# A change to a kernel

A Trainium2 kernel in raw Bass. Each change is traced through the code before it is run; then its result is given, and at the end why.

## The inputs

From the reference program:

~~~python
D_MODEL = 1024
BATCH = 1
SEQ = 512
DEPTH = 1
PLE_DIM = 256
HEAD_DIM = 64
D_CONF = 3 * D_MODEL // 8
D_SHORT = 3 * D_MODEL // 8
D_POOL = D_MODEL - D_CONF - D_SHORT
D_IN = 2 * D_CONF + 3 * D_SHORT + D_POOL
IN_SPLITS = tuple(int(v) for v in np.cumsum([D_CONF, D_CONF, D_SHORT, D_SHORT, D_SHORT]))
CONF_KERNEL = 31
SHORT_KERNEL = 3
POOL_WINDOWS = (2, 4, 8, 16)
N_POOL_GROUPS = len(POOL_WINDOWS)
POOL_GROUP = D_POOL // N_POOL_GROUPS
N_EXPERTS = 32
TOP_K = 4
D_EXPERT = D_MODEL
SWIGLU_LIMIT = 7.0
SWIGLU_ALPHA = 1.702
MOE_BLOCK = 128
LN_EPS = 1e-5
DEEPNORM_ALPHA = float((2 * DEPTH) ** 0.25)
DEEPNORM_BETA = float((8 * DEPTH) ** -0.25)
ATTN_WIDTH = D_MODEL // 2
ATTN_HEADS = 8
ATTN_HEAD_DIM = ATTN_WIDTH // ATTN_HEADS
DILATED_PAIRS = ((128, 1), (512, 4), (2048, 16))
ATTN_BLOCK = 128
ROPE_THETA = 10000.0
HGRN_WIDTH = D_MODEL - ATTN_WIDTH
HGRN_EXPAND = 128
HGRN_HEADS = HGRN_WIDTH // HGRN_EXPAND
HGRN_CHUNK = 16
NORM_EPS = 1e-6
def setup_inputs(seed=0):
    out = dict(first_inputs(seed))
    for name, value in second_inputs(seed + 1).items():
        if name != "x":
            out[name + "_2"] = value
    return out
def setup_inputs(seed=0):
    import zlib
    import numpy as np
    out = dict(_drawn_inputs(seed))
    spreads = {}
    factors = {'conv_a_b': 2.698,
     'ln_a_b': 3.908,
     'router_b': 2.71,
     'b_gate_up': 7.932,
     'b_down': 5.238,
     'norm1_w_2': 4.296,
     'hgrn_norm_w_2': 6.846,
     'norm2_w_2': 13.47,
     'final_norm_w_2': 7.444}
    for name, (base, spread) in spreads.items():
        noise = np.random.default_rng([zlib.crc32(name.encode()), seed]).standard_normal(out[name].shape)
        drawn = base * np.exp(spread * noise) if base else spread * noise
        out[name] = __import__('jax').numpy.asarray(drawn.astype(out[name].dtype))
    for name, factor in factors.items():
        out[name] = (out[name] * factor).astype(out[name].dtype)
    return out
~~~

## The kernel

This version passes the check below. Parts that the changes do not touch are left out, as marked.

~~~python
from contextlib import ExitStack
import numpy as np
import concourse.bass as bass
from concourse import mybir
ALU = mybir.AluOpType
ACT = mybir.ActivationFunctionType
AX = mybir.AxisListType
F32 = mybir.dt.float32
F32R = mybir.dt.float32r
I32 = mybir.dt.int32
U32 = mybir.dt.uint32
P = 128
S = 512
D = 1024
KT = D // P
TT = S // P
# ... lines 17 to 22 left out
E = 32
TOPK = 4
# ... lines 25 to 30 left out
CAP = 96
BLOCKS = (S * TOPK + E * (CAP - 1)) // CAP
TABLE = BLOCKS + 4
LEAST_BLOCKS = -(-S * TOPK // CAP)
MAX_PER_EXPERT = -(-S // CAP)
META = 64
NB_META = 57
META_T = META - 1
META_LAST = META - 2
CHUNKS = 2
ROUNDS = 3
GU_PIECES = 8
PIECES = 12
ORDER = [0, 1, 10, 11, 2, 3, 4, 5, 6, 7, 8, 9]
PLACE = [ORDER.index(i) for i in range(PIECES)]
# ... lines 46 to 66 left out
CH = 4096
# ... lines 68 to 99 left out
    def wait(self, but=0):
        self.eng.wait_ge(self.sem, self.base + self.n - but)
def build(nc, a):
    ctx = ExitStack()
    with ctx:
# ... lines 105 to 109 left out
        with ExitStack() as alias:
            ring_r = [alias.enter_context(nc.sbuf_tensor(f"ring_r{n}", [P, w], F32R)) for n, w in enumerate(parts)]
            room_r = alias.enter_context(nc.sbuf_tensor("room_r", [P, 24576], F32R))
# ... lines 113 to 124 left out
        meta = sb("meta", [1, META], I32)
        small = sb("small", [P, 128])
        bank = [ctx.enter_context(nc.psum_tensor(f"bank{i}", [P, 512], F32)) for i in range(8)]
        def v(at, n):
            return room[:, at:at + n]
        def vr(at, n):
            return room_r[:, at:at + n]
# ... lines 132 to 136 left out
        def pcol(name, n=0):
            return par[:, PAR[name] + n:PAR[name] + n + 1]
        eps_ln, eps_rms = pcol("eps", 0), pcol("eps", 1)
        ident = cst[:, 0:P]
        ones = cst[:, P:2 * P]
        before = cst[:, 2 * P:3 * P]
        xT = v(0, KT * S).rearrange("p (k t) -> p k t", k=KT)
        x_hi = ring_at(5 * CH, KT * S, ring_r).rearrange("p (k t) -> p k t", k=KT)
        x_lo = ring_at(4 * CH, KT * S, ring_r).rearrange("p (k t) -> p k t", k=KT)
# ... lines 146 to 158 left out
        AV, AG, CG, BV, BG, PL = [0, 2, 4], [1, 3, 5], [6, 8, 10], [7, 9, 11], [14, 15, 16], [12, 13]
        mixT = [z[:, j, :] for j in AV + BG + PL]
        SPLIT = [0, 1, 2, 6, 7]
        mixT_hi = {k: vr(n * S, S) for n, k in enumerate(SPLIT)}
        mixT_lo = {k: vr(4096 + (AV + BG + PL)[k] * S, S) for k in SPLIT}
# ... lines 164 to 176 left out
        GT = vr(9216, S)
# ... lines 178 to 180 left out
        gmat = v(10880, TT * E).rearrange("p (i e) -> p i e", i=TT)
        pos = v(11008, TT * E).rearrange("p (i e) -> p i e", i=TT)
        logit = v(11136, TT * E).rearrange("p (i e) -> p i e", i=TT)
# ... lines 184 to 194 stand in the diff
        up_sb = v(5120, 512)
        sig_sb = v(5632, 512)
        act_sb = [v(6144, 512), v(6656, 512)]
        actT_hi = vr(2048, KT * P).rearrange("p (k s) -> p k s", k=KT)
        actT_lo = vr(3072, KT * P).rearrange("p (k s) -> p k s", k=KT)
# ... lines 200 to 202 left out
        w_hi = [vr(at, HW) for at in (20480, 22528, 14336, 9216)]
# ... lines 204 to 218 left out
        metaf = v(7168, META)
# ... lines 220 to 224 left out
        uT_hi = vr(0, KT * S).rearrange("p (k t) -> p k t", k=KT)
# ... lines 226 to 248 left out
        mixed_hi = [vr(15616, S), ring_at(3 * CH + 7 * S, S, ring_r), None, None] + [vr(8192 + k * S, S) for k in range(HG_HEADS)]
        hg_lo, hg_hi = (vr(at, HG_HEADS * S).rearrange("p (h t) -> p h t", h=HG_HEADS) for at in (0, 8192))
# ... lines 251 to 253 left out
        wo2_hi = [[vr(2048 + n * 1024, 2 * S), vr(4096 + n * 2048, 4 * S)] for n in range(2)]
# ... lines 255 to 263 left out
        u2T_hi = vr(0, KT * S).rearrange("p (k t) -> p k t", k=KT)
        u2T_lo = vr(20480, KT * S).rearrange("p (k t) -> p k t", k=KT)
# ... lines 266 to 278 left out
        slot_dram = nc.dram_tensor("slot_rows", (TABLE * CAP, 4), U32).ap()
        names = """xT_in consts_in xtok_in start_in ln_rows_in late_in table_zeroed h_out scattered y_out z_ready z_evac
            pads_ready conv_ready sq_ready mean_ready var_ready std_ready ln_a_ready sgl_ready pool_in_ready
# ... lines 282 to 288 stand in the diff
            hmix_ready sc_ready sc_done e2_ready pn_ready pt_ready pt_evac pv_ready pv_evac o2_ready h3_ready
            u2T_hi u2T_lo f_ready fs_ready f_evac fhi_done flo_done kt_hi kt_lo fd_ready
            out_ready out_written pool_waited dve_steps pool_steps moe_dve lb_ready
# ... lines 292 to 307 left out
        def after(b, s):
            return b * PIECES + (s + 1)
# ... lines 310 to 324 left out
            q = 2 - n
            eng.wait_ge(chunk_in[q], 16 * (PRE_SLOT.count(q) + len(range(q, HALVES, RING2)) + 1))
            return slot(q).rearrange("p (k c) -> p k c", k=KT)
        def bdn_bank(g):
            return bank[3] if g == 6 else bank[5 * (g % 2)]
        def xt_bank(b, q):
            return bank[6 + q] if isinstance(b, int) and b == 0 else bank[q]
        def ffn_used(f):
            return 2 * f + 2 if f < FFN_T else 2 * FFN_T + (f - FFN_T) + 1
        block = ctx.enter_context(nc.Block())
        @block.sync
        def _(sp):
            x_rows = a["xT"].rearrange("p (k t) -> p k t", k=KT)
# ... lines 338 to 348 left out
                  .then_inc(chunk_in[PRE_SLOT[n]], 16)
            sp.wait_ge(s["meta_ready"], 3)
            T = sp.value_load(meta[0:1, META_T:META_T + 1], min_val=LEAST_BLOCKS, max_val=BLOCKS)
# ... lines 352 to 357 stand in the diff
                    elif i == 6:
                        sp.wait_ge(s["plep_ready"], 2 * TT)
                    elif i == 7:
                        sp.wait_ge(s["bdn_ready"], 2 * TT)
                    elif i == 8:
                        sp.wait_ge(s["pleg_ready"], 2 * TT)
                    sp.dma_start(raw_w[i], a["wmoe"][bass.ts(expert, 1), i].rearrange("o p n -> (o p) n"))\
# ... lines 365 to 367 left out
            sp.dma_start(rowvec[:, 0:D], a["rows"][2:3, :].broadcast_to([P, D])).then_inc(s["ln_rows_in"], 16)
            sp.dma_start(rowvec[:, D:2 * D], a["rows"][3:4, :].broadcast_to([P, D])).then_inc(s["ln_rows_in"], 16)
            def more_loads(b):
                with sp.If(b[0] < T):
# ... lines 372 to 374 left out
            with sp.Fori(1, BLOCKS, ROUNDS) as b:
                more_loads([b + q for q in range(ROUNDS)])
            for n in range(HALVES):
                if n < RING2:
                    sp.wait_ge(s["used"], last * PIECES + (PLACE[2 * n + 1] + 1))
# ... lines 380 to 382 left out
                if n == 1:
                    sp.wait_ge(s["y_out"], last * 16)
                    for i in range(TT):
                        sp.dma_start(acc[:, i, :], sum_dram[i * P:(i + 1) * P, :]).then_inc(sum_in[i], 16)
                if n == 2:
                    sp.wait_ge(s["used"], last * PIECES + (PLACE[7] + 1))
                    sp.dma_start(token_row[0:CAP, :], a["tokens"].broadcast_to([CAP, S])).then_inc(s["late_in"], 16)
# ... lines 390 to 394 left out
            for f in range(FFN_HALVES):
                if f == 0:
                    sp.wait_ge(s["vt_ready"], 8)
                elif f == 2:
                    sp.wait_ge(s["sc_done"], HEADS * TT)
                    sp.wait_ge(s["oT_ready"], TT)
                elif f >= FRAW:
                    sp.wait_ge(s["flo_done"], HALVES + WO_PARTS + f - FRAW + 1)
                sp.dma_start(fraw_w[f % FRAW], a["wf"][f]).then_inc(chunk_in[3 + f % FRAW], 16)
                if f == 2 * FRAW:
                    sp.wait_ge(s["o2_ready"], 2 * TT)
                    sp.dma_start(rowvec[:, 0:D], a["rows"][4:5, :].broadcast_to([P, D])).then_inc(s["ln_rows_in"], 16)
# ... lines 407 to 415 left out
        def _(pool):
            step = Steps(pool, s["pool_steps"])
# ... lines 418 to 424 left out
            for i in range(TT):
                pool.wait_ge(s["hn_ready"], TT)
                pool.tensor_tensor(acc[:, i, :], hn[:, i, :], rowvec[:, 0:D], ALU.mult).then_inc(s["h_ready"], 1)
                pool.wait_ge(s["h_ready"], 2 * i + 1)
# ... lines 429 to 439 stand in the diff
                for k in range(TOPK):
                    c = i * TOPK + k
                    pool.indirect_dma_start(slot_dram, bass.IndirectOffsetOnAxis(ap=dest[:, c:c + 1], axis=0),
# ... lines 443 to 448 left out
            T = pool.value_load(meta[0:1, META_T:META_T + 1], min_val=LEAST_BLOCKS, max_val=BLOCKS)
            def wait_counted(name, value):
                pool.wait_ge(s[name], value)
                pool.sem_inc(s["pool_waited"], 1)
            def gather(b):
                pool.tensor_copy(idx_tok[0:CAP, :], places[0:CAP, bass.ds(b, 1), 1]).then_inc(s["tok_kept"], 1)
                wait_counted("tok_kept", b + 1)
# ... lines 456 to 463 stand in the diff
            def rows_out(b):
                wait_counted("y_copied", b * 2 + 2)
                wait_counted("idx_kept", b * 2 + 2)
                pool.indirect_dma_start(sum_dram, bass.IndirectOffsetOnAxis(ap=idx_row[0:CAP, :], axis=0),
                                        y_sb[0:CAP, :], None, bounds_check=S + CAP - 1, compute_op=ALU.add)\
# ... lines 469 to 488 stand in the diff
            pool.wait_ge(s["sum_begun"], 16 * TT)
            def more_pool(b):
                with pool.If(b[0] < T):
# ... lines 492 to 494 left out
            with pool.Fori(1, BLOCKS, ROUNDS) as b:
# ... lines 496 to 508 left out
        def _(act):
# ... lines 510 to 515 left out
            act.dma_start(rb[:, :], a["rb"].broadcast_to([P, E])).then_inc(s["consts_in"], 16)
            act.dma_start(eiota[:, :], a["eiota"].broadcast_to([P, E])).then_inc(s["consts_in"], 16)
            act.dma_start(pairs[:, :].bitcast(I32), a["pairs"]).then_inc(s["consts_in"], 16)
            act.dma_start(blockid[:, :], a["blockid"].broadcast_to([P, META])).then_inc(s["consts_in"], 16)
            def z_hi(c):
                chunk(act, c)
                act.activation(zw_hi[c], zw_raw[c], ACT.Copy).then_inc(s["zhi_done"], 1)
            act.wait_ge(s["xT_in"], 32)
            act.activation(x_hi[:, 0:KT // 2, :], xT[:, 0:KT // 2, :], ACT.Copy).then_inc(s["zhi_done"], 1)
            act.activation(x_hi[:, KT // 2:KT, :], xT[:, KT // 2:KT, :], ACT.Copy).then_inc(s["zhi_done"], 1)
            z_hi(1)
            for j in range(17):
# ... lines 528 to 531 left out
                act.activation(dst, bank[j % 4][:, :], ACT.Sigmoid if j in AG else ACT.Copy).then_inc(s["z_evac"], 1)
# ... lines 533 to 538 left out
            for rows in WO_ROWS:
                for n in range(2):
                    chunk(act, 5 + n)
                    act.activation(wo_hi[n][:, rows], wo_raw[n][:, rows], ACT.Copy).then_inc(s["zhi_done"], 1)
            def mix_hi(k):
                act.activation(mixT_hi[k], mixT[k], ACT.Copy).then_inc(s["zhi_done"], 1)
# ... lines 545 to 548 left out
            act.activation(rs_a, bank[5][:, :], ACT.Sqrt, bias=eps_ln, scale=1.0 / C_CONF).then_inc(s["std_ready"], 1)
            for i in range(2):
                act.wait_ge(s["pool_out_ready"], i + 1)
                act.activation(z[:, PL[i], :], bank[6 + i][:, :], ACT.Copy, scale=pcol("pool_scale", i))\
# ... lines 553 to 562 left out
            for i in range(TT):
                act.wait_ge(s["v1_ready"], i + 1)
                act.activation(rstd[:, i:i + 1], mva[:, i, 1:2], ACT.Sqrt, bias=eps_ln).then_inc(s["s1_ready"], 1)
# ... lines 566 to 568 left out
            for k in range(0, KT, 2):
                act.wait_ge(s["hnT_ready"], k + 1)
                act.activation(hT[:, k, :], bank[k][:, :], ACT.Identity, bias=pcol("ln1_b", k), scale=pcol("ln1_g", k))\
                   .then_inc(s["hT_done_a"], 1)
            act.wait_ge(s["router_ready"], 1)
            act.activation(lgT[0:E, :], bank[0][0:E, :], ACT.Copy).then_inc(s["lgT_ready"], 1)
            act.wait_ge(s["e_ready"], 1)
            act.activation(gate[:, :, :], gate[:, :, :], ACT.Exp).then_inc(s["e_ready"], 1)
            def split_hi(b, s_, first=False, end=None):
                landed(act, b, s_)
                if end is not None:
                    act.wait_ge(s["used"], after(end, PIECES + s_ - 4))
# ... lines 581 to 587 stand in the diff
                    act.wait_ge(s["used"], s_ - 3)
                elif s_ == 6:
                    act.wait_ge(s["plep_ready"], 2 * TT)
                elif s_ == 7:
                    act.wait_ge(s["bdn_ready"], 2 * TT)
                act.activation(w_hi[s_ % PAIRS], raw_w[ORDER[s_]], ACT.Copy)\
                   .then_inc(s["hi_done"], counted(first or end is not None, s_))
            def ple_gate(g):
# ... lines 596 to 600 left out
                act.activation(pproj[g % 4], bank[3 + g % 2][:, :], ACT.Copy).then_inc(s["ple_parts"], 1)
            act.wait_ge(s["h_ready"], 2 * TT)
            act.wait_ge(s["hnT_ready"], KT)
            def gathered_hi(b):
                act.wait_ge(s["xt_ready"], b + 1)
                for q in range(2):
                    ins = act.activation(xT_hi[:, 4 * q:4 * q + 4, 0:CAP],
                                         xt_bank(b, q)[:, 0:4 * CAP].rearrange("p (k s) -> p k s", k=4), ACT.Copy)
                ins.then_inc(s["x_hi"], 1)
            for g in range(2 * TT):
# ... lines 611 to 614 left out
                if g == 2 * TT - 2:
                    split_hi(0, 0, True)
                if g == 2:
                    act.wait_ge(s["gT_ready"], 1)
                    act.activation(GT, bank[6][:, :], ACT.Copy).then_inc(s["GT_ready"], 1)
# ... lines 620 to 628 stand in the diff
            def sigmoids(b, c):
                act.wait_ge(s["gate_done"], b * CHUNKS + (c + 1))
                act.activation(sig_sb[0:CAP, :], bank[2 * c][0:CAP, :], ACT.Sigmoid, scale=SW_ALPHA)\
                   .then_inc(s["sig_done"], 1)
            def turned_hi(b, c):
                act.wait_ge(s["turned"], b * CHUNKS + (c + 1))
# ... lines 635 to 640 stand in the diff
                for n in range(2):
                    act.activation(y_sb[0:CAP, n * 512:(n + 1) * 512], bank[6 + n][0:CAP, :], ACT.Copy,
                                   scale=gate_cur[0:CAP, :]).then_inc(s["y_copied"], 1)
            def first_chunk(b, first=False):
                sigmoids(b, 0)
                split_hi(b, 9, first)
                split_hi(b, 10, first)
# ... lines 648 to 654 stand in the diff
                half_in(act, h)
                act.activation(p_hi[h % RING2], p_raw[h % RING2], ACT.Copy).then_inc(s["fhi_done"], 1)
            def block_act(b):
                split_hi(b, 0)
# ... lines 659 to 667 stand in the diff
                first_chunk(b)
            def rest_act(b):
                sigmoids(last, 1)
                split_hi(b, 2, end=last)
                turned_hi(last, 1)
                split_hi(b, 3, end=last)
                half_hi(0)
                half_hi(1)
                outputs(last)
            def more_act(b):
                with act.If(b[0] < T):
# ... lines 679 to 681 left out
            with act.Fori(1, BLOCKS + 1, ROUNDS) as b:
                with act.If(b <= T):
                    more_act([b + q for q in range(ROUNDS)])
                    with act.If(T < b + ROUNDS):
                        rest_act(T)
            def deviation(i):
                act.wait_ge(s["v1_ready"], TT + i + 1)
                act.activation(rstd[:, i:i + 1], mva[:, i, 1:2], ACT.Sqrt, bias=eps_ln).then_inc(s["s2_ready"], 1)
            def mean_square(i):
# ... lines 691 to 693 left out
                act.activation(rstd[:, 4 + i:5 + i], rstd[:, 4 + i:5 + i], ACT.Sqrt, bias=eps_rms, scale=1.0 / D)\
                   .then_inc(s["ss_ready"], 1)
            def normed(i):
                act.wait_ge(s["x2_ready"], X2_ROOT[i])
                act.activation(un[:, i, :], h2[:, i, :], ACT.Copy, scale=rstd[:, 4 + i:5 + i]).then_inc(s["un_ready"], 1)
# ... lines 699 to 708 left out
            for k in range(KT):
                act.wait_ge(s["unT_ready"], k + 1)
                act.activation(uT_hi[:, k, :], bank[k][:, :], ACT.Copy, scale=pcol("norm1", k)).then_inc(s["uT_done_a"], 1)
# ... lines 712 to 714 left out
            for j in range(20):
# ... lines 716 to 722 left out
                else:
# ... lines 724 to 726 left out
                    act.activation(raw[:, m % 2, :], bank[j % 2][:, :], ACT.Copy).then_inc(s["p_evac"], 1)
# ... lines 728 to 739 left out
            def probs_out(u):
# ... lines 741 to 744 left out
                act.activation(pTa[i], bank[2 + u % 2][:, 0:(i + 1) * P], ACT.Copy).then_inc(s["pt_evac"], 1)
# ... lines 746 to 766 left out
            def wo_part_hi(q, n):
                out_rows(act, n)
                act.activation(wo2_hi[n][q], wo2_raw[n][:, wo_rows[q]], ACT.Copy).then_inc(s["fhi_done"], 1)
            def head_pair_hi(k):
                act.wait_ge(s["pv_evac"], 2 * k + 2)
                act.activation(mixed_hi[k], mixed[k], ACT.Copy).then_inc(s["fhi_done"], 1)
# ... lines 773 to 798 left out
            act.activation(hms, hms, ACT.Sqrt, bias=eps_rms, scale=1.0 / P).then_inc(s["ostd_ready"], 1)
# ... lines 800 to 804 left out
            for j in range(TT):
                act.wait_ge(s["hmix_ready"], j + 1)
                act.activation(hg_hi[:, :, j * P:(j + 1) * P], mix_hg[:, :, j * P:(j + 1) * P], ACT.Copy).then_inc(s["fhi_done"], 1)
            def ffn_hi(f):
# ... lines 809 to 813 left out
                act.activation(f_hi[f % FPAIRS], fraw_w[f % FRAW], ACT.Copy).then_inc(s["fhi_done"], 1)
            def tile_hi(k):
# ... lines 816 to 818 left out
                act.activation(kt_hi[:, k % 4, :], fact[:, k, :], ACT.Copy).then_inc(s["kt_hi"], 1)
# ... lines 820 to 826 left out
            for k in range(KT):
                act.wait_ge(s["unT_ready"], KT + k + 1)
                act.activation(u2T_hi[:, k, :], bank[k][:, :], ACT.Copy, scale=pcol("norm2", k)).then_inc(s["u2T_hi"], 1)
# ... lines 830 to 860 left out
        def _(pe):
# ... lines 862 to 872 left out
            def first_tile(j, ks):
                for k in ks:
                    ins = pe.matmul(bank[j][:, :], w0[:, j // 2, k, j % 2 * P:(j % 2 + 1) * P], xT[:, k, :], start=(k == 0), stop=(k == KT - 1),
                                    skip_group_check=True)
# ... lines 877 to 906 left out
            accumulate(bank[4][:, :], [(ones, z[:, t, :]) for t in AV]).then_inc(s["asum_ready"], 1)
# ... lines 908 to 913 left out
            accumulate(bank[5][:, :], [(ones, z[:, t, :]) for t in AG]).then_inc(s["var_ready"], 1)
# ... lines 915 to 948 left out
            for k in range(KT):
                hn_turn(TT - 1, k).then_inc(s["hnT_ready"], 1)
            for k in range(KT):
                pe.wait_ge(s["hT_done_v"] if k % 2 else s["hT_done_a"], k // 2 + 1)
                ins = pe.matmul(bank[0][0:E, :], rw[:, k, :], hT[:, k, :], start=(k == 0), stop=(k == KT - 1),
                                skip_group_check=True)
# ... lines 955 to 991 left out
            def gathered(b):
                pe.wait_ge(s["rows_in"], b * 16 + 16)
# ... lines 994 to 997 left out
            def bias_down(g):
                i, n = divmod(g, 2)
                if g >= 2:
                    pe.wait_ge(s["bdn_done"], g - 1)
# ... lines 1002 to 1011 left out
            for g in range(4, 2 * TT):
# ... lines 1013 to 1018 left out
                    gathered(0)
                bias_down(2 * g - 8)
                bias_down(2 * g - 7)
# ... lines 1022 to 1039 stand in the diff
                pe.wait_ge(s["lo_done"], after(b, s_))
                hi, lo = (w.rearrange("p (k h n) -> p k h n", k=2, h=2) for w in (w_hi[s_ % PAIRS], w_lo[i]))
                for q in range(2):
                    k = 2 * at + q
                    for h in range(2):
                        ins = product(bank[2 * c + h][:, :], xT_hi[:, k, :], xT_lo[:, k, :],
                                      hi[:, q, h, :], lo[:, q, h, :], False, k == KT - 1)
                        if k == KT - 1 and h == 0:
                            ins.then_inc(s["gate_done"], 1)
                ins.then_inc(s["used"], counted(first, s_))
            def down(b, s_, edge=False):
                i = ORDER[s_]
                d = i - GU_PIECES
                pe.wait_ge(s["lo_done"], after(b, s_))
                hi, lo = (w.rearrange("p (r c) -> p r c", r=2) for w in (w_hi[s_ % PAIRS], w_lo[i]))
# ... lines 1055 to 1060 left out
                ins.then_inc(s["used"], counted(edge, s_))
            def rest_of_down(b, last=False):
                pe.wait_ge(s["act_lo"], b * CHUNKS)
                down(b, 2, last)
# ... lines 1065 to 1072 stand in the diff
                    rest_of_down(b)
                gate_up(b, 4)
                gate_up(b, 5)
# ... lines 1076 to 1082 stand in the diff
                gate_up(b, 8)
                gate_up(b, 9)
                gathered(b + 1)
                if not first:
                    pe.wait_ge(s["y_copied"], b * 2)
                pe.wait_ge(s["act_lo"], b * CHUNKS + 1)
                down(b, 10)
                down(b, 11)
                turn(b, 1)
            block_pe(0, True)
            def sum_begun(i):
                pe.wait_ge(sum_in[i], 16)
                for n in range(2):
                    pe.matmul(bank[2 * i + n][:, :], ident, acc[:, i, n * 512:(n + 1) * 512], start=True, stop=False,
                              skip_group_check=True)
            def sum_ended(i):
                for n in range(2):
                    ins = pe.matmul(bank[2 * i + n][:, :], token_sel[0:CAP, i * P:(i + 1) * P],
                                    y_sb[0:CAP, n * 512:(n + 1) * 512], start=False, stop=True, skip_group_check=True)
# ... lines 1102 to 1111 left out
            def more_pe(b):
                with pe.If(b[0] < T):
                    block_pe(b[0], False)
                    if b[1:]:
                        more_pe(b[1:])
            with pe.Fori(1, BLOCKS + 1, ROUNDS) as b:
                with pe.If(b <= T):
                    more_pe([b + q for q in range(ROUNDS)])
                    with pe.If(T < b + ROUNDS):
# ... lines 1121 to 1127 stand in the diff
                for k in range(KT):
                    ins = pe.transpose(bank[k][:, i * P:(i + 1) * P], un[:, i, k * P:(k + 1) * P], ident)
                    if i == TT - 1:
                        ins.then_inc(s["unT_ready"], 1)
            def p_tile(j):
# ... lines 1133 to 1136 left out
                elif 6 <= j < 10:
                    pe.wait_ge(s["hsig_ready"], j - 1)
                elif 10 <= j < 14:
                    pe.wait_ge(s["p_evac_v"], j - 5)
                elif j >= 14:
# ... lines 1142 to 1337 left out
        def _(dve):
            step = Steps(dve, s["dve_steps"])
            def z_lo(c):
                dve.wait_ge(s["zhi_done"], 2 + c)
                dve.tensor_tensor(zw_lo[c], zw_raw[c], zw_hi[c].bitcast(F32), ALU.subtract).then_inc(s["zlo_done"], 1)
# ... lines 1343 to 1353 left out
            def conv(i):
# ... lines 1355 to 1365 left out
                dve.scalar_tensor_tensor(o[0], o[0], pcol("conv_a_b", i), o[1], ALU.add, ALU.add).then_inc(s["conv_ready"], 1)
# ... lines 1367 to 1388 left out
            for i in range(NC_T):
                dve.tensor_tensor(z[:, AV[i], :], z[:, AV[i], :], mu_a, ALU.subtract).then_inc(s["mean_ready"], 1)
            for i in range(2):
# ... lines 1392 to 1401 left out
                dve.tensor_tensor(dst, dst, src[:, POOL_PAD:PP], ALU.subtract).then_inc(s["pool_in_ready"], 1)
# ... lines 1403 to 1406 left out
            def mix_lo(k, ready):
                dve.wait_ge(s["zhi_done"], ready)
                dve.tensor_tensor(mixT_lo[k], mixT[k], mixT_hi[k].bitcast(F32), ALU.subtract).then_inc(s["zlo_done"], 1)
# ... lines 1410 to 1449 left out
            for k in range(1, KT, 2):
                dve.wait_ge(s["hnT_ready"], k + 1)
# ... lines 1452 to 1462 left out
            dve.tensor_reduce(mask, oh.rearrange("p i k e -> p i e k"), AX.X, ALU.add).then_inc(s["mask_ready"], 1)
# ... lines 1464 to 1468 left out
            step(dve.tensor_tensor(gate[:, :, :], gate[:, :, :], gsum[:, :].unsqueeze(2).broadcast_to([P, TT, TOPK]),
# ... lines 1470 to 1472 left out
            step(dve.tensor_tensor(ohw, oh, gate[:, :, :].unsqueeze(3).broadcast_to([P, TT, TOPK, E]), ALU.mult))
            dve.tensor_reduce(gmat, ohw.rearrange("p i k e -> p i e k"), AX.X, ALU.add).then_inc(s["gm_ready"], 1)
            dve.wait_ge(s["gm_ready"], 1)
            dve.wait_ge(s["mix_ready"], 2 * TT)
            dve.tensor_copy(gates, gmat.unsqueeze(2).broadcast_to([P, TT, 4, E])).then_inc(s["gm_ready"], 1)
# ... lines 1478 to 1481 left out
            for m in range(1, MAX_PER_EXPERT):
                step(dve.scalar_tensor_tensor(nblk, count, float(m * CAP), nblk, ALU.is_gt, ALU.add))
            step(dve.tensor_tensor_scan(end, ones[:, 0:E], nblk, 0.0, ALU.mult, ALU.add))
            step(dve.tensor_tensor(first_slot, end, nblk, ALU.subtract))
            step(dve.tensor_scalar(first_slot, first_slot, float(CAP), None, ALU.mult))
            step(dve.tensor_tensor(pos, bank[5][:, 0:TT * E].rearrange("p (i e) -> p i e", i=TT),
                                   first_slot.unsqueeze(1).broadcast_to([P, TT, E]), ALU.add))
            dve.wait_ge(s["gm_ready"], 1)
            step(dve.tensor_tensor(ohw, oh, pos.unsqueeze(2).broadcast_to([P, TT, TOPK, E]), ALU.mult))
            step(dve.tensor_reduce(destf[:, :].rearrange("p (i k) -> p i k", i=TT), ohw, AX.X, ALU.add))
            whole = small[:, 0:TT * TOPK]
            step(dve.tensor_scalar(whole, destf[:, :], 1.0 / CAP, 0.5 / CAP - 0.5, ALU.mult, ALU.add))
            step(dve.tensor_scalar(whole, whole, 12582912.0, None, ALU.add))
            step(dve.tensor_scalar(whole, whole, 12582912.0, None, ALU.subtract))
            step(dve.tensor_scalar(whole, whole, float(1 - CAP * TABLE), None, ALU.mult))
            step(dve.scalar_tensor_tensor(destf[:, :], destf[:, :], float(TABLE), whole, ALU.mult, ALU.add))
            dve.tensor_copy(dest[:, :], destf[:, :]).then_inc(s["dest_ready"], 1)
            be = cmp_be.rearrange("p (b e) -> p b e", e=E)
            step(dve.tensor_tensor(be, end.unsqueeze(1).broadcast_to([P, NB_META, E]),
# ... lines 1501 to 1507 stand in the diff
               .then_inc(s["meta_ready"], 1)
            dve.tensor_copy(meta[0:1, META_T:META], end[0:1, E - 1:E]).then_inc(s["meta_ready"], 1)
            dve.wait_ge(s["bdn_parts"], 1)
            dve.tensor_tensor(bdn_parts[2 * E:P, :], bdn[2 * E:P, :], bdn_parts[2 * E:P, :].bitcast(F32), ALU.subtract)\
               .then_inc(s["bdn_parts"], 1)
            dve.wait_ge(s["GT_ready"], 1)
# ... lines 1514 to 1522 stand in the diff
                dve.tensor_tensor(w_lo[i], raw_w[i], w_hi[s_ % PAIRS].bitcast(F32), ALU.subtract)\
                   .then_inc(s["lo_done"], counted(edge, s_))
            dve.wait_ge(s["h_out"], 16 * TT)
            def gathered_lo(b):
                dve.wait_ge(s["x_hi"], b + 1)
                for q in range(2):
                    ins = dve.tensor_tensor(xT_lo[:, 4 * q:4 * q + 4, 0:CAP],
                                            xt_bank(b, q)[:, 0:4 * CAP].rearrange("p (k s) -> p k s", k=4),
                                            xT_hi[:, 4 * q:4 * q + 4, 0:CAP].bitcast(F32), ALU.subtract)
                ins.then_inc(s["x_lo"], 1)
            def gated(g):
# ... lines 1534 to 1539 left out
                step(dve.scalar_tensor_tensor(part, part, ALPHA, plet, ALU.mult, ALU.add))
            def biased(g):
                part = acc[:, g // 2, g % 2 * 512:(g % 2 + 1) * 512]
                dve.wait_ge(s["bdn_ready"], g + 1)
                dve.tensor_tensor(part, part, bdn_bank(g)[:, :], ALU.add).then_inc(s["bdn_done"], 1)
# ... lines 1545 to 1555 left out
            T = dve.value_load(meta[0:1, META_T:META_T + 1], min_val=LEAST_BLOCKS, max_val=BLOCKS)
            last = dve.value_load(meta[0:1, META_LAST:META_LAST + 1], min_val=LEAST_BLOCKS - 1, max_val=BLOCKS - 1)
            def turned_lo(b, c):
                dve.wait_ge(s["act_hi"], b * CHUNKS + (c + 1))
                dve.tensor_tensor(actT_lo[:, 4 * c:4 * c + 4, 0:CAP],
                                  bank[4 + c][:, 0:4 * CAP].rearrange("p (k s) -> p k s", k=4),
                                  actT_hi[:, 4 * c:4 * c + 4, 0:CAP].bitcast(F32), ALU.subtract)\
                   .then_inc(s["act_lo"], 1)
            def activations(b, c):
                own = Steps(dve, s["moe_dve"], b * (2 * CHUNKS) + 2 * c)
                up, sig = up_sb[0:CAP, :], sig_sb[0:CAP, :]
                dve.wait_ge(s["used"], after(b, 5 + 4 * c))
                own.mark(dve.tensor_scalar(up, bank[2 * c + 1][0:CAP, :], 1.0 - LIMIT, 1.0 + LIMIT, ALU.max, ALU.min))
                dve.wait_ge(s["sig_done"], b * CHUNKS + (c + 1))
                own(dve.tensor_tensor(sig, bank[2 * c][0:CAP, :], sig, ALU.mult))
                dve.scalar_tensor_tensor(act_sb[c][0:CAP, :], sig, TOP_GATE, up, ALU.min, ALU.mult)\
                   .then_inc(s["act_ready"], 1)
# ... lines 1573 to 1640 left out
            dve.wait_ge(s["idx_kept"], T * 2)
# ... lines 1642 to 1657 left out
            for k in range(KT):
                dve.wait_ge(s["uT_done_a"], k + 1)
                dve.scalar_tensor_tensor(uT_lo[k], bank[k][:, :], pcol("norm1", k), uT_hi[:, k, :].bitcast(F32),
                                         ALU.mult, ALU.subtract).then_inc(s["uT_done_v"], 1)
# ... lines 1662 to 1667 left out
            dve.tensor_tensor(e1, l1, top, ALU.subtract).then_inc(s["lb_ready"], 1)
# ... lines 1669 to 1689 left out
            def rotate(m):
# ... lines 1691 to 1696 left out
                dve.tensor_tensor(qkT[:, m, :], qkT[:, m, :], swp[:, m % 2, :], ALU.add).then_inc(s["rot_done"], 1)
# ... lines 1698 to 1741 left out
            def masked(u):
# ... lines 1743 to 1745 left out
                dve.tensor_tensor_reduce(sc[i], bank[u % 2][:, 0:w], madd[:, S - w:S], -SCALE, -NEG * 4,
                                         ALU.add, ALU.min, att_s[:, i:i + 1]).then_inc(s["sc_done"], 1)
# ... lines 1748 to 1757 left out
            def head_pair_lo(k, part):
                dve.wait_ge(s["fhi_done"], HALVES + part)
                dve.tensor_tensor(mixed_lo[k], mixed[k], mixed_hi[k].bitcast(F32), ALU.subtract).then_inc(s["flo_done"], 1)
# ... lines 1761 to 1805 left out
            for i in range(TT):
                for n in range(2):
# ... lines 1808 to 1810 left out
                    dve.tensor_tensor(part, part, bank[g][:, :], ALU.add).then_inc(s["h3_ready"], 1)
# ... lines 1812 to 1814 left out
            for k in range(KT):
                dve.wait_ge(s["u2T_hi"], k + 1)
                dve.scalar_tensor_tensor(u2T_lo[:, k, :], bank[k][:, :], pcol("norm2", k), u2T_hi[:, k, :].bitcast(F32),
                                         ALU.mult, ALU.subtract).then_inc(s["u2T_lo"], 1)
# ... lines 1819 to 1834 left out
            def added(i, n):
                part = h2[:, i, n * 512:(n + 1) * 512]
                dve.tensor_tensor(part, part, bank[2 * i + n][:, :], ALU.add).then_inc(s["h3_ready"], 1)
# ... lines 1838 to 1851 left out
            dve.tensor_scalar(rstd[:, 1:2], rstd[:, 0:1], 1.0 / D, NORM_EPS, ALU.mult, ALU.add).then_inc(s["h3_ready"], 1)
# ... lines 1853 to 1890 left out
def kernel(**inputs):
# ... lines 1892 to 1934 left out
         np.tile(np.array([[LN_EPS, NORM_EPS]], np.float32), (P, 1)), c.pop("expert")], axis=1)
# ... lines 1936 to 1946 left out
    bgu = np.zeros((P, 4 * 512), np.float32)
# ... lines 1948 to 1960 left out
~~~

## The check

Each version is built for the chip and then run in the instruction-level simulator with its race detector on. The run must end, and the outputs must be finite and agree with the reference within bounds. A version can fail by a data race, a semaphore race, a deadlock, NaN or inf, wrong values, a read of memory that it has not written, or a refusal by the build. The simulator fills memory that was never written with NaN and refuses most reads of bytes that still belong to an earlier tile.

## Change 1, to the kernel above

~~~diff
--- before.py
+++ after.py
@@ -184,11 +184,9 @@
         cmp_be = v(4096, NB_META * E)
         plet = v(6656, S)
         lgT = v(6016, S)
-        braw = v(20480, 4 * 512)
-        bias_tab = vr(12288, 4 * 512)
-        sel_cur = vr(7680, P)
+        bias_wide = v(12288, 4 * 512)
+        bias_row = v(4096, 4 * 512)[CAP:CAP + 1, :]
         spare_cols = vr(0, 4 * KT * P).rearrange("p (k s) -> p k s", k=4 * KT)[:, :, CAP:P]
-        sel_all = v(7808, NB_META)
         xg = v(4096, D)
         xT_hi = vr(0, KT * P).rearrange("p (k s) -> p k s", k=KT)
         xT_lo = vr(1024, KT * P).rearrange("p (k s) -> p k s", k=KT)
@@ -282,7 +280,7 @@
             pool_ready short_ready zhi_done zlo_done lgT_ready pool_out_ready mixT_ready mix_ready mix_evac v1_ready s1_ready hn_ready hT_done_a
             hT_done_v hnT_ready h_ready router_ready mask_ready pos_ready e_ready meta_ready dest_ready
             gm_ready gT_ready GT_ready bdn_parts pleg_ready plep_ready ple_parts ple_evac bdn_ready bdn_done idx_in sum_begun
-            idx_kept tok_kept rows_in bias_in bias_one bias_hi bias_split sel_ready hi_done lo_done used gate_done
+            idx_kept tok_kept rows_in bias_in bias_spread seeded hi_done lo_done used gate_done
             sig_done act_ready xt_ready x_hi x_lo turned act_hi act_lo y_copied row_sel_ready sums_ready c2_in s2_ready x2_ready ss_ready
             un_ready unT_ready uT_done_a uT_done_v p_ready p_evac hsig_ready rot_done fK_ready lv_ready lv_upd
             lv_copied asum_ready p_evac_v vt_ready vt_evac o_ready o_evac ostd_ready on_ready oT_ready
@@ -352,6 +350,9 @@
             last = sp.value_load(meta[0:1, META_LAST:META_LAST + 1], min_val=LEAST_BLOCKS - 1, max_val=BLOCKS - 1)
             def block_loads(b, first):
                 expert = sp.value_load(meta[0:1, bass.ts(b, 1)], min_val=0, max_val=E - 1)
+                if not first:
+                    sp.wait_ge(s["bias_spread"], b)
+                sp.dma_start(bias_row, a["bgu"][bass.ts(expert, 1), :]).then_inc(s["bias_in"], 16)
                 for i in range(PIECES):
                     if not first:
                         sp.wait_ge(s["used"], after(b, PLACE[i]) if i >= 10 else after(b - 1, PLACE[i]))
@@ -429,11 +430,6 @@
                 pool.tensor_tensor(acc[:, i, :], acc[:, i, :], rowvec[:, D:2 * D], ALU.add).then_inc(s["h_ready"], 1)
                 pool.wait_ge(s["h_ready"], 2 * i + 2)
                 pool.dma_start(h_dram[i * P:(i + 1) * P, :], acc[:, i, :]).then_inc(s["h_out"], 16)
-            pool.wait_ge(s["hnT_ready"], KT)
-            pool.dma_start(braw, a["bgu"]).then_inc(s["bias_in"], 16)
-            pool.wait_ge(s["bias_in"], 16)
-            up_bias = braw.rearrange("p (c h n) -> p c h n", c=CHUNKS, h=2)[0:2 * E, :, 1, :]
-            pool.tensor_scalar(up_bias, up_bias, 1.0, None, ALU.add).then_inc(s["bias_one"], 1)
             pool.wait_ge(s["table_zeroed"], 16)
             pool.wait_ge(s["dest_ready"], 1)
             for i in range(TT):
@@ -456,8 +452,11 @@
                 pool.indirect_dma_start(xg[0:CAP, :], None, h_dram,
                                         bass.IndirectOffsetOnAxis(ap=idx_tok[0:CAP, :], axis=0))\
                     .then_inc(s["rows_in"], 16)
-            def select(b):
-                pool.tensor_copy(sel_cur, sel_all[:, bass.ds(b, 1)].broadcast_to([P, P])).then_inc(s["sel_ready"], 1)
+            def spread_bias(b, first):
+                wait_counted("bias_in", b * 16 + 16)
+                if not first:
+                    wait_counted("seeded", b * CHUNKS)
+                pool.partition_broadcast(bias_wide, bias_row).then_inc(s["bias_spread"], 1)
             def keep_rows(b):
                 pool.tensor_copy(idx_row[0:CAP, :], places[0:CAP, bass.ds(b, 1), 0]).then_inc(s["idx_kept"], 1)
                 pool.tensor_copy(gate_cur[0:CAP, :], places[0:CAP, bass.ds(b, 1), 2].bitcast(F32)).then_inc(s["idx_kept"], 1)
@@ -469,20 +468,22 @@
                     .then_inc(s["y_out"], 16)
             def block_pool(b, first):
                 wait_counted("rows_in", b * 16 + 16)
+                if not first:
+                    spread_bias(b, first)
                 wait_counted("xt_ready", b + 1)
                 gather(b + 1)
                 if not first:
                     rows_out(b - 1)
                     wait_counted("y_out", b * 16)
                 keep_rows(b)
-                wait_counted("used", after(b, PLACE[4]))
-                select(b + 1)
             gather(0)
             for i in range(TT):
                 if i == TT - 1:
                     pool.wait_ge(s["pleg_ready"], 2 * TT)
                     step(pool.memset(spare_cols.bitcast(F32), 0.0))
-                    select(0)
+                if i == 0:
+                    wait_counted("rows_in", 16)
+                    spread_bias(0, True)
                 pool.wait_ge(s["bdn_done"], 2 * i + 2)
                 pool.dma_start(sum_dram[i * P:(i + 1) * P, :], acc[:, i, :]).then_inc(s["sum_begun"], 16)
             block_pool(0, True)
@@ -581,7 +582,7 @@
                 elif not first or s_ >= 8:
                     act.wait_ge(s["used"], after(b, s_ - 4))
                 elif s_ == 0:
-                    act.wait_ge(s["bias_split"], 1)
+                    pass
                 elif s_ == 1:
                     act.wait_ge(s["ple_evac"], 2 * TT)
                 elif s_ in (4, 5):
@@ -620,9 +621,6 @@
                 if g == 0:
                     act.wait_ge(s["late_in"], 32)
                     act.activation(bdn_parts, bdn, ACT.Copy).then_inc(s["bdn_parts"], 1)
-                if g == 1:
-                    act.wait_ge(s["bias_one"], 1)
-                    act.activation(bias_tab, braw, ACT.Copy).then_inc(s["bias_hi"], 1)
             act.wait_ge(s["meta_ready"], 3)
             T = act.value_load(meta[0:1, META_T:META_T + 1], min_val=LEAST_BLOCKS, max_val=BLOCKS)
             last = act.value_load(meta[0:1, META_LAST:META_LAST + 1], min_val=LEAST_BLOCKS - 1, max_val=BLOCKS - 1)
@@ -635,6 +633,20 @@
                 act.activation(actT_hi[:, 4 * c:4 * c + 4, 0:CAP],
                                bank[4 + c][:, 0:4 * CAP].rearrange("p (k s) -> p k s", k=4), ACT.Copy)\
                    .then_inc(s["act_hi"], 1)
+            def seeds(b, c, first=False):
+                if c == 0:
+                    act.wait_ge(s["bias_spread"], b + 1)
+                    if first:
+                        act.wait_ge(s["bdn_done"], 2 * TT)
+                    else:
+                        act.wait_ge(s["x_lo"], b + 1)
+                elif not first:
+                    act.wait_ge(s["act_ready"], b * CHUNKS)
+                for h in range(2):
+                    q = 2 * c + h
+                    ins = act.activation(bank[q][:, :], bias_wide[:, q * 512:(q + 1) * 512], ACT.Identity if h else ACT.Copy,
+                                         **(dict(bias=ones[:, 0:1]) if h else {}))
+                ins.then_inc(s["seeded"], 1)
             def outputs(b):
                 act.wait_ge(s["used"], after(b + 1, 3))
                 act.wait_ge(s["idx_kept"], b * 2 + 2)
@@ -648,7 +660,10 @@
                 turned_hi(b, 0)
                 split_hi(b, 11, first)
             split_hi(0, 1, True)
-            for s_ in range(4, 9):
+            seeds(0, 0, True)
+            split_hi(0, 4, True)
+            seeds(0, 1, True)
+            for s_ in range(5, 9):
                 split_hi(0, s_, True)
             first_chunk(0, True)
             def half_hi(h):
@@ -659,9 +674,12 @@
                 sigmoids(b - 1, 1)
                 gathered_hi(b)
                 split_hi(b, 1)
+                seeds(b, 0)
                 split_hi(b, 2)
                 turned_hi(b - 1, 1)
-                for s_ in range(3, 8):
+                split_hi(b, 3)
+                seeds(b, 1)
+                for s_ in range(4, 8):
                     split_hi(b, s_)
                 outputs(b - 1)
                 split_hi(b, 8)
@@ -1022,18 +1040,12 @@
             pe.wait_ge(s["meta_ready"], 3)
             T = pe.value_load(meta[0:1, META_T:META_T + 1], min_val=LEAST_BLOCKS, max_val=BLOCKS)
             pe.wait_ge(s["ple_parts"], 2 * TT - 1)
-            pe.wait_ge(s["bias_split"], 1)
             def turn(b, c):
                 pe.wait_ge(s["act_ready"], b * CHUNKS + (c + 1))
                 for r in range(4):
                     ins = pe.transpose(bank[4 + c][:, r * CAP:(r + 1) * CAP],
                                        act_sb[c][0:CAP, r * P:(r + 1) * P], ident[0:CAP, 0:CAP])
                 ins.then_inc(s["turned"], 1)
-            def biases(c):
-                for h in range(2):
-                    q = 2 * c + h
-                    pe.matmul(bank[q][:, :], sel_cur, bias_tab[:, q * 512:(q + 1) * 512], start=True, stop=False,
-                              skip_group_check=True)
             def gate_up(b, s_, first=False):
                 i = ORDER[s_]
                 c, at = divmod(i, 4)
@@ -1065,8 +1077,7 @@
                 down(b, 3)
             def block_pe(b, first):
                 pe.wait_ge(s["x_lo"], b + 1)
-                pe.wait_ge(s["sel_ready"], b + 1)
-                biases(0)
+                pe.wait_ge(s["seeded"], b * CHUNKS + 1)
                 gate_up(b, 0, first)
                 gate_up(b, 1, first)
                 if not first:
@@ -1076,7 +1087,7 @@
                 if first:
                     pe.wait_ge(s["ple_parts"], 2 * TT)
                     pe.wait_ge(s["bdn_done"], 2 * TT)
-                biases(1)
+                pe.wait_ge(s["seeded"], b * CHUNKS + 2)
                 gate_up(b, 6)
                 gate_up(b, 7)
                 turn(b, 0)
@@ -1121,7 +1132,6 @@
                         sum_begun(0)
                         rest_of_down(T, True)
                         token_sums(T)
-            pe.wait_ge(s["sel_ready"], T + 1)
             pe.wait_ge(s["x2_ready"], X2_FIRST[TT - 1])
             for i in range(TT):
                 pe.wait_ge(s["un_ready"], i + 1)
@@ -1501,7 +1511,6 @@
                                    blockid[:, 0:NB_META].unsqueeze(2).broadcast_to([P, NB_META, E]), ALU.is_le))
             step(dve.tensor_reduce(metaf[:, 0:NB_META], be, AX.X, ALU.add))
             step(dve.tensor_scalar(metaf[:, 0:NB_META], metaf[:, 0:NB_META], float(E - 1), None, ALU.min))
-            step(dve.tensor_scalar(sel_all, metaf[:, 0:NB_META], pcol("expert"), None, ALU.is_equal))
             dve.tensor_copy(meta[0:1, 0:NB_META], metaf[0:1, 0:NB_META]).then_inc(s["meta_ready"], 1)
             step(dve.tensor_scalar(metaf[0:1, META_LAST:META_LAST + 1], end[0:1, E - 1:E], -1.0, None, ALU.add))
             dve.tensor_copy(meta[0:1, META_LAST:META_LAST + 1], metaf[0:1, META_LAST:META_LAST + 1])\
@@ -1514,9 +1523,6 @@
             for r in (1, 3):
                 rows = slice(r * E, (r + 1) * E)
                 dve.tensor_tensor(GT[rows, :], bank[6][rows, :], GT[rows, :].bitcast(F32), ALU.subtract).then_inc(s["GT_ready"], 1)
-            dve.wait_ge(s["bias_hi"], 1)
-            dve.tensor_tensor(bias_tab[E:2 * E, :], braw[E:2 * E, :], bias_tab[E:2 * E, :].bitcast(F32), ALU.subtract)\
-               .then_inc(s["bias_split"], 1)
             def split_lo(b, s_, edge=False):
                 i = ORDER[s_]
                 dve.wait_ge(s["hi_done"], after(b, s_))
~~~

### Trace

1. The diff in order.
 - Layout: `braw`, `bias_tab`, `sel_cur`, `sel_all` go. `bias_wide` (room 12288..14335) and `bias_row` (partition 96, room 4096..6143) come.
 - Semaphores: `bias_one`, `bias_hi`, `bias_split`, `sel_ready` go. `bias_spread` and `seeded` come.
 - SP: one row of `bgu` per block goes into `bias_row`.
 - Pool: the table load, +1 and `select` go. `spread_bias` broadcasts the row to 128 partitions.
 - ACT: `s_ == 0` no longer waits; the `bias_tab` copy goes; `seeds` writes banks 0/1 (c=0) and 2/3 (c=1).
 - PE: the `biases(c)` matmuls with `start=True` go, replaced by waits on `seeded`.
 - DVE: `sel_all` and the low part of `bias_tab` go.

2. Does `bias_row` share bytes with live tiles? Columns 4096..6143 overlap `xg`, `up_sb` and `sig_sb`, but their printed uses take rows `0:CAP` = 0..95, and the row is partition 96. `lgT` is used on rows 0:32. `cmp_be` covers 4096..5919 on all rows; its last printed read is the reduce into `metaf`, before `meta_ready` reaches 3, and SP waits for 3. These overlaps are closed on the printed lines.

3. Counts for the new row. Block 0: SP adds 16, Pool waits `bias_in` 16, then `bias_spread` becomes 1. Block 1: SP waits `bias_spread` 1 before overwriting the row; Pool waits 32 and `seeded` 2, so both seeds of block 0 have read `bias_wide`. Block b: SP waits b, Pool waits 16b+16 and 2b. At the end there is no load for block T, and `block_pool(b)` spreads only for b itself. The counts match.

4. Operands. `partition_broadcast` runs on Pool and touches SBUF only. Its source begins at partition 96; the Trainium skill does not give a start rule for it. The seed is a ScalarE write of fp32 into PSUM, which is a legal 4-byte write. `bias=ones[:, 0:1]` is a [P,1] operand, and Identity gives bias + 1 for the up half (q = 1 and 3), matching the removed `tensor_scalar(... 1.0 ...)` on `h` = 1.

5. Who orders the seed against other users of the banks? For b ≥ 1, c=0: banks 0 and 1 hold the transposed gather. ACT itself read them in `gathered_hi(b)`, and DVE's read is closed by `x_lo` b+1. For c=1: ACT read bank 2 in `sigmoids(b - 1, 1)`, DVE read banks 2 and 3 before `act_ready` 2b, and the seed waits for that. PE starts after `seeded` 2b+1 and 2b+2. For block 0, `bdn_done` 8 covers the bias reads of banks 0, 3 and 5. No bank conflict is visible.

6. Can the waits close a ring? In block 0 ACT runs splits 0 and 1, then waits for `bdn_done` 8. PE issues `bias_down` up to 7 before `block_pe`, and Pool's spread at i = 0 stands before its first `bdn_done` wait. DVE's order of `biased` against the first `split_lo` calls lies in lines 1545 to 1555, left out. If `biased(7)` stood after `split_lo(0, 4)`, ACT would wait on itself through DVE; the printed lines do not show that. For a middle block, `x_lo` b+1 comes from DVE after `x_hi` b+1, which ACT issued before `seeds(b, 0)`. `seeded` 2b for the spread comes from the previous block. No ring is printed.

7. What does the removed `w_hi[0]` wait protect? It held the write of room 20480..22527 until `braw` was consumed. `braw` no longer exists, and ACT still waits `hnT_ready` KT earlier. The removed wait served only the removed buffer.

8. How does the first gate matmul treat the seed? `gate_up` calls `product(bank[2 * c + h][:, :], ..., False, k == KT - 1)`, so the start flag is false on the first product too. Before the change, `biases(c)` issued `start=True` over 512 columns: it cleared the written-bits and set them on every column, and the products added. The PSUM page of the Trainium skill says that ScalarE writes neither set nor clear the bits, and that a matmul without the flag adds where the bit is set and overwrites where it is clear. Adding therefore depends on the bits left by the last TensorE instructions.

9. Which instructions are those for banks 0 and 1 at b = 1? `xt_bank(1, q)` is `bank[q]`, so `gathered(1)`, issued by `block_pe(0, True)` after `gate_up(0, 9)`, turns eight 128-column pieces of `xg` into banks 0 and 1. The readers take `[:, 0:4 * CAP]`, four pieces of 96 columns, 0..383. The bodies in lines 994 to 997 are left out, so the flag of each transpose is to be settled otherwise.

10. Could no transpose there carry the start flag? Banks 0 and 1 had just been accumulated over 512 columns by block 0's gate products, so their bits were set everywhere. An fp32 transpose without the flag would add the gate sums to xT, and the kernel that passes would be wrong. So at least the first transpose in each bank starts a group, and that clears the bits of the whole 2 KiB bank in the quadrants it writes. Only columns within 0..383 can be set afterwards; if every piece carries the flag, only the last one, 96 columns, stays set. Columns 384..511 are clear in either case.

11. Does anything set them before the products? After `gathered(b + 1)`, PE runs `down` 10 and 11, then `turn(b, 1)` into bank 5. Next is `block_pe(b + 1)`, which waits for `x_lo` and `seeded` and goes to `gate_up(b + 1, 0)`. `down` supplies the y result that `outputs` reads in banks 6 and 7. Nothing full-width reaches banks 0 and 1. The first product at columns 384..511 overwrites the ACT seed; later ones add to the product.

12. What is lost? Gate bias for at least 128 of 512 columns of chunk 0, and for the up half of the same columns both the bias and the +1. Up loses its 1 in (up + 1) and the clamp `1.0 - LIMIT..1.0 + LIMIT` is off centre. This happens for every block from 1 to T-1, with T at least 22. `b_gate_up` is scaled by 7.932, so the loss is large. All values stay finite. Banks 2 and 3 in steady blocks keep full-width bits from the previous products, so their seeds survive.

13. Weighing. The lost seeds occur on every schedule. The order of `biased` in hidden lines, and the partition-96 source of the broadcast, remain lesser risks that nothing printed confirms. The forecast is a run that ends with finite but wrong values.

Verdict before the run: it gives wrong values (chance of passing: 4 in 100).

### Result

The version failed with a data race.

~~~text
RaceCondition: Single-core race (core 0)
READ(room_r) without proper synchronization with prior op WRITE(room_r) which is Pool instruction #47, but this READ is only synchronized with Pool instructions through #43.
Prior Instruction I-797 :  PL Memset wait:S[pleg_ready]>=8 out=[dt.float32@room_r_set+96:[[24576, 128], [128, 32], [1, 32]]] mode=Const constant=0  update:S[pool_steps]++1
Current Instruction I-3096 :  PE Matmult wait:S[lo_done]>=1 out=[dt.float32@bank0_set:[[512, 128], [1, 512]]] in=[dt.float32r@room_r_set+20480:[[24576, 128], [1, 512]], dt.float32r@room_r_set:[[24576, 128], [1, 128]]] start_tensor_calc=False stop_tensor_calc=False tile_size=(128, 128) tile_position=(0, 0) 
~~~

## Trying a fix

The message pairs Pool instruction #47, the memset of `spare_cols` (I-797, from room column 96), with a PE matmul (I-3096) reading 128 columns from column 0 of the room. PE is ordered only after Pool #43. Before the change `select(0)` stood behind the memset and PE waited for `sel_ready`. The change removed that path, and `spread_bias(0, True)` runs at i = 0, ahead of the memset at i = 3, so `bias_spread` and `seeded` do not cover it. Spreading after the memset restores the order through existing waits. Steps 8 to 12 show a second fault that must be mended: banks 0 and 1 lack set bits on columns 384 to 511. PE can set all bits after `x_lo`, before ACT seeds; block 0 is given this for banks 2 and 3 also.

~~~diff
--- before.py
+++ after.py
@@ -281,5 +281,5 @@
             hT_done_v hnT_ready h_ready router_ready mask_ready pos_ready e_ready meta_ready dest_ready
             gm_ready gT_ready GT_ready bdn_parts pleg_ready plep_ready ple_parts ple_evac bdn_ready bdn_done idx_in sum_begun
-            idx_kept tok_kept rows_in bias_in bias_spread seeded hi_done lo_done used gate_done
+            idx_kept tok_kept rows_in bias_in bias_spread opened seeded hi_done lo_done used gate_done
             sig_done act_ready xt_ready x_hi x_lo turned act_hi act_lo y_copied row_sel_ready sums_ready c2_in s2_ready x2_ready ss_ready
             un_ready unT_ready uT_done_a uT_done_v p_ready p_evac hsig_ready rot_done fK_ready lv_ready lv_upd
@@ -482,5 +482,4 @@
                     pool.wait_ge(s["pleg_ready"], 2 * TT)
                     step(pool.memset(spare_cols.bitcast(F32), 0.0))
-                if i == 0:
                     wait_counted("rows_in", 16)
                     spread_bias(0, True)
@@ -637,4 +636,5 @@
                 if c == 0:
                     act.wait_ge(s["bias_spread"], b + 1)
+                    act.wait_ge(s["opened"], b + 1)
                     if first:
                         act.wait_ge(s["bdn_done"], 2 * TT)
@@ -1047,4 +1047,10 @@
                                        act_sb[c][0:CAP, r * P:(r + 1) * P], ident[0:CAP, 0:CAP])
                 ins.then_inc(s["turned"], 1)
+            def open_banks(banks):
+                for q in banks:
+                    for r in range(4):
+                        ins = pe.matmul(bank[q][:, r * P:(r + 1) * P], ident, ident, start=(r == 0), stop=False,
+                                        skip_group_check=True)
+                ins.then_inc(s["opened"], 1)
             def gate_up(b, s_, first=False):
                 i = ORDER[s_]
@@ -1078,4 +1084,8 @@
             def block_pe(b, first):
                 pe.wait_ge(s["x_lo"], b + 1)
+                if first:
+                    pe.wait_ge(s["ple_parts"], 2 * TT)
+                    pe.wait_ge(s["bdn_done"], 2 * TT)
+                open_banks(range(4 if first else 2))
                 pe.wait_ge(s["seeded"], b * CHUNKS + 1)
                 gate_up(b, 0, first)
~~~

The memset now precedes `bias_spread` 1, then `seeded` 1, then PE's first product. The `ident` matmuls start each bank once and set the bits on all 512 columns; ACT then replaces their data, and the products add to the seed. `opened` rises once per block, matching b + 1. The new wait could close a ring if DVE, in left-out lines, finished `activations(b - 1, 1)` only after `split_lo(b, 2)`; the ACT order makes that unlikely. Hidden users of `pool_waited` and other lost orders of the removed waits weigh more. Chance of passing: 62 in 100.

The patched version passed the check.

The run confirms the order and ends with right values; it was not run on a chip. The patch cures both faults, but the spread and `bank` openings were tested only together. The first spread now waits for the memset, and block 0's openings wait for `ple_parts` and `bdn_done`, so the later pair of waits repeats them. That block 0 needs the openings, in banks 2 and 3 too, is not shown: the bits that its banks hold before the seeds depend on left-out lines. PE again writes banks 0 and 1 full-width in every block. The forecast's DVE order was a guess at left-out lines.

## Why change 1 failed

The rule that decides the reported fault is the checker's: a read must be synchronized with the prior write. Before the change `pe.wait_ge(s["sel_ready"], b + 1)` protected the pair, because its producer was issued behind the memset.

The second fault has its own rule, from the PSUM page of the Trainium skill: a ScalarE write leaves the written-bits alone, and a matmul without the start flag adds only where the bit is set. A seed counts only if TensorE last left the bits set on its whole width; `biases(c)` did that with `start=True`.

From the code, a chip would likely not give wrong values through the first pair. The spare columns only make output rows 96..127, and the printed readers of the gate and up products (`sigmoids` and `activations`) take `[0:CAP]`. That is not run.

The trace in hindsight. No step visited the removed `pe.wait_ge(s["sel_ready"], b + 1)`. Step 1 listed the name as gone, and step 7 traced only the ACT wait on `bias_split`, concluding for that one buffer. Step 5 checked the replacement `seeded` for banks, not for what else `sel_ready` had ordered. The context line `step(pool.memset(spare_cols.bitcast(F32), 0.0))`, directly above the removed `select(0)`, shows it.

Steps 8 to 12 name a second fault, the lost seeds from block 1 on. The race stopped the first run, so no run shows it by itself. The reasoning agrees with the PSUM rules of the Trainium skill, and a chip would be harmed by it. The patched version closes it: `open_banks` sets the bits after the gather has been read and before ACT seeds. Step 13 ranked that fault without a happens-before check of block 0, and its forecast of a run that ends was false.

To carry over. When a change removes a compute producer and the wait on it, list what else the wait ordered: the earlier compute on the producer's engine, and whatever else this engine had waited for. For each item that the waiting engine still depends on, check that the replacement or another wait still orders it.
